# A change to a kernel

A Trainium2 kernel in Tile. Each change is traced through the code before it is run; then its result is given, and at the end why.

## The inputs

From the reference program:

~~~python
D_MODEL = 1024
BATCH = 1
SEQ = 256
DEPTH = 2
CTX_LEN = 256
GRID_W = 64
HEAD_DIM = 64
ROPE_THETA = 10000.0
EPS = 1e-6
Q_BLOCK = 128
N_BRANCH = 4
BRANCH_WIDTH = 256
A_HEADS = 4
A_KV_HEADS = 2
B_HEADS = 4
B_Q_RANK = 256
B_KV_RANK = 128
B_NOPE = 64
B_ROPE = 32
B_V = 64
C_HEADS = 4
C_KV_HEADS = 2
WINDOW = 128
WIN_BLOCK = 128
POOL_WINDOWS = (2, 4, 8, 16)
POOL_GROUPS = 4
POOL_DIM = 64
D_FF = ((8 * D_MODEL + 3 * 256 - 1) // (3 * 256)) * 256
IN_SPLITS = (A_HEADS * HEAD_DIM, A_KV_HEADS * HEAD_DIM, A_KV_HEADS * HEAD_DIM,
             B_Q_RANK, B_KV_RANK, B_ROPE,
             C_HEADS * HEAD_DIM, C_KV_HEADS * HEAD_DIM, C_KV_HEADS * HEAD_DIM,
             POOL_GROUPS * POOL_DIM, N_BRANCH * D_MODEL)
D_IN = sum(IN_SPLITS)
kernel_name = 'hybrid_prefix_diffusion_block'
_drawn_inputs = setup_inputs
def setup_inputs(seed: int = 0) -> dict:
    key = jax.random.key(seed)
    ks = iter(jax.random.split(key, 32))
    f32 = jnp.float32
    L = DEPTH
    def nrm(shape, fan_in):
        return jax.random.normal(next(ks), shape, f32) * fan_in ** -0.5
    def gain(shape, noise=0.02):
        return 1.0 + noise * jax.random.normal(next(ks), shape, f32)
    return {
        'x': jax.random.normal(next(ks), (BATCH, SEQ, D_MODEL), f32),
        'c': jax.random.normal(next(ks), (BATCH, D_MODEL), f32),
        'ctx': jax.random.normal(next(ks), (BATCH, CTX_LEN, D_MODEL), f32),
        'c_ctx': jax.random.normal(next(ks), (D_MODEL,), f32),
        'ada_w': nrm((L, D_MODEL, 6 * D_MODEL), D_MODEL),
        'ada_b': 0.02 * jax.random.normal(next(ks), (L, 6 * D_MODEL), f32),
        'mix_pre_g': gain((L, D_MODEL)),
        'mix_post_g': gain((L, D_MODEL)),
        'ffn_pre_g': gain((L, D_MODEL)),
        'ffn_post_g': gain((L, D_MODEL)),
        'w_in': nrm((L, D_MODEL, D_IN), D_MODEL),
        'a_qn_g': gain((L, HEAD_DIM)),
        'a_kn_g': gain((L, HEAD_DIM)),
        'b_qa_g': gain((L, B_Q_RANK)),
        'b_kva_g': gain((L, B_KV_RANK)),
        'b_w_qb': nrm((L, B_Q_RANK, B_HEADS * (B_NOPE + B_ROPE)), B_Q_RANK),
        'b_w_kvb': nrm((L, B_KV_RANK, B_HEADS * (B_NOPE + B_V)), B_KV_RANK),
        'c_sink': jax.random.normal(next(ks), (L, C_HEADS), f32),
        'd_w_pool': nrm((L, POOL_GROUPS, POOL_DIM, POOL_DIM), POOL_DIM),
        'd_scale': gain((L, POOL_GROUPS * POOL_DIM), 0.1),
        'w_branch': nrm((L, N_BRANCH, BRANCH_WIDTH, D_MODEL), BRANCH_WIDTH),
        'w_out': nrm((L, D_MODEL, D_MODEL), D_MODEL),
        'w_ffn1': nrm((L, D_MODEL, D_FF), D_MODEL),
        'w_ffn3': nrm((L, D_MODEL, D_FF), D_MODEL),
        'w_ffn2': nrm((L, D_FF, D_MODEL), D_FF),
    }
def setup_inputs(seed=0):
    import zlib
    import numpy as np
    out = dict(_drawn_inputs(seed))
    spreads = {}
    factors = {'mix_pre_g': 3.89,
     'mix_post_g': 3.946,
     'ffn_pre_g': 3.545,
     'ffn_post_g': 4.506,
     'a_qn_g': 8.0,
     'a_kn_g': 8.0,
     'b_qa_g': 8.0,
     'b_kva_g': 8.0,
     'c_sink': 8.0}
    for name, (base, spread) in spreads.items():
        noise = np.random.default_rng([zlib.crc32(name.encode()), seed]).standard_normal(out[name].shape)
        drawn = base * np.exp(spread * noise) if base else spread * noise
        out[name] = jnp.asarray(drawn.astype(out[name].dtype))
    for name, factor in factors.items():
        out[name] = (out[name] * factor).astype(out[name].dtype)
    return out
~~~

## The kernel

This version passes the check below. Parts that the changes do not touch are left out, as marked.

~~~python
from contextlib import ExitStack
import numpy as np
import concourse.bass as bass
import concourse.tile as tile
from concourse import mybir
F = mybir.dt.float32
R = mybir.dt.float32r
BF = mybir.dt.bfloat16
AF = mybir.ActivationFunctionType
ALU = mybir.AluOpType
AX = mybir.AxisListType
D = 1024
NK = 8
LAYERS = 2
D_FF = 2816
NF = D_FF // 128
# ... lines 17 to 22 stand in the diff
    row, col = (t // 64).astype(np.float32), (t % 64).astype(np.float32)
    def rope(rot):
        n = rot // 4
        inv = np.float32(10000.0) ** (-np.arange(n, dtype=np.float32) / np.float32(n))
        ang = np.concatenate([row[:, None] * inv, col[:, None] * inv], axis=-1).astype(np.float32)
        c, s = np.cos(ang).astype(np.float32), np.sin(ang).astype(np.float32)
        return np.concatenate([c, c, -s, s], axis=-1)
    def tok(a):
        return np.ascontiguousarray(a.reshape(2, 128, -1).transpose(1, 0, 2))
    r64, r32 = tok(rope(64)), tok(rope(32))
    pool = np.zeros((4, 256, 256), np.float32)
    for g, w in enumerate((2, 4, 8, 16)):
# ... lines 35 to 40 left out
    mask = np.zeros((128, 2, 128), np.float32)
    mask[:, 0][i[None, :] > i[:, None]] = NEG
    mask[:, 1][i[None, :] < i[:, None]] = NEG
    return {"rope64": r64, "rope32": r32, "pool": pool, "mask": mask, "ident": np.eye(128, dtype=np.float32)}
class Backbone:
    def __init__(self, tc, ctx, d):
        self.tc, self.nc, self.d = tc, tc.nc, d
        p = lambda name, bufs=1, **k: ctx.enter_context(tc.tile_pool(name=name, bufs=bufs, **k))
        self.const = p("const")
        self.wp = p("w")
        self.hp = p("h")
        self.mp = p("m")
        self.ap_ = p("ada")
        self.small = p("small", 5)
        self.psg = p("psg", 4, space=bass.MemoryType.PSUM)
        self.psa = p("psa", 4, space=bass.MemoryType.PSUM)
    def act(self, out, in_, func=AF.Copy, **k):
        return self.nc.scalar.activation(out, in_, func, **k)
    def tt(self, out, a, b, op):
        return self.nc.vector.tensor_tensor(out=out, in0=a, in1=b, op=op)
    def ts(self, out, a, s1, s2=None, op0=ALU.mult, op1=ALU.add):
        if s2 is None:
            return self.nc.vector.tensor_scalar(out=out, in0=a, scalar1=s1, scalar2=None, op0=op0)
        return self.nc.vector.tensor_scalar(out=out, in0=a, scalar1=s1, scalar2=s2, op0=op0, op1=op1)
    def stt(self, out, a, s, b, op0, op1):
        return self.nc.vector.scalar_tensor_tensor(out=out, in0=a, scalar=s, in1=b, op0=op0, op1=op1)
    def split(self, h, l, src, scale=None):
        if scale is None:
            self.act(h, src)
            self.tt(l, src, h.bitcast(F), ALU.subtract)
        else:
            self.act(h, src, scale=scale)
            self.stt(l, src, scale, h.bitcast(F), ALU.mult, ALU.subtract)
    def sm(self, n, tag):
        return self.small.tile([128, n], F, tag=tag, name=tag)
# ... lines 76 to 81 left out
    def wload(self, src, nk, n):
        raw = self.wp.tile([128, 1024], F, tag="raw", name="raw", bufs=3)
# ... lines 84 to 86 left out
        for k0 in range(0, nk, step):
            m = min(step, nk - k0)
            h = self.wp.tile([128, 512], R, tag="wh", name="wh", bufs=WB)
            l = self.wp.tile([128, 512], R, tag="wl", name="wl", bufs=WB)
            self.split(h[:, 0:m * n], l[:, 0:m * n], rv[:, k0:k0 + m].rearrange("p k n -> p (k n)"))
            out += [(h[:, i * n:(i + 1) * n], l[:, i * n:(i + 1) * n]) for i in range(m)]
        return out
    def wunit(self, w, c0, n, k0=0, nk=NK):
        v = w.rearrange("(k p) n -> p k n", p=128)
        out = []
        for k in range(k0, k0 + nk, 4):
            m = min(4, k0 + nk - k)
            out += self.wload(v[:, k:k + m, c0:c0 + n], m, n)
        return out
    def gemm(self, jobs, nk):
        for k in range(nk):
            for ps, lhs, rhs, opens in jobs:
                (ah, al), (bh, bl) = lhs[k], rhs[k]
                mm, last = self.nc.tensor.matmul, k == nk - 1
                mm(ps, ah, bh, start=k == 0 and opens, stop=False, skip_group_check=True)
                mm(ps, ah, bl, start=False, stop=False, skip_group_check=True)
                mm(ps, al, bh, start=False, stop=last, skip_group_check=True)
    def gemm1(self, ps, lhs, rhs):
        self.gemm([(ps, lhs, rhs, True)], len(lhs))
    def tr(self, out, in_):
        k = in_.shape[0]
        self.nc.tensor.transpose(out, in_, self.ident[0:k, 0:k])
    def pg(self):
        return self.psg.tile([128, 512], F, tag="g", name="g")
    def pa(self):
        return self.psa.tile([128, 512], F, tag="a", name="a")
    def setup(self):
        nc, d, c = self.nc, self.d, self.const
        t = lambda shape, name, dt=F: c.tile(shape, dt, name=name, tag=name)
        self.ident = t([128, 128], "ident")
        nc.sync.dma_start(self.ident, d["ident"])
# ... lines 123 to 129 stand in the diff
        self.mhalf = t([128, 8], "mhalf")
        nc.vector.memset(self.mhalf, -0.5)
        ps = self.pa()
        self.tr(ps[:, 0:16], cin)
        th, u = t([128, 16], "silu_t"), t([128, 16], "silu_u")
        self.cs = t([128, 2, 8], "cs")
        self.act(th, ps[:, 0:16], AF.Tanh, scale=0.5)
        self.stt(u, th, 1.0, ps[:, 0:16], ALU.add, ALU.mult)
        self.ts(self.cs.rearrange("p a b -> p (a b)"), u, 0.5)
    def setup2(self):
        nc, d, c = self.nc, self.d, self.const
        t = lambda shape, name, dt=F: c.tile(shape, dt, name=name, tag=name)
        g = nc.gpsimd.dma_start
        self.cols = []
        for l in range(LAYERS):
# ... lines 145 to 154 left out
            ps = self.pa()
            self.tr(ps[:, 0:85], vin)
            col = t([128, 85], f"cols{l}")
            self.act(col, ps[:, 0:85])
            self.cols.append(dict(mix=col[:, 0:8], ffn=col[:, 8:16], ada=col[:, 16:64], ds=col[:, 64:66],
# ... lines 160 to 165 left out
        self.mask, self.identb = t([128, 2, 128], "mask", BF), t([128, 128], "identb", BF)
        nc.vector.tensor_copy(self.mask, mf)
        nc.vector.tensor_copy(self.identb, self.ident)
    def layer_consts(self, l):
# ... lines 170 to 172 left out
        gk = t([128, 2, 64], "gk")
        g(gk[:, 0], d["a_qn_g"][l].partition_broadcast(128))
        g(gk[:, 1], d["a_kn_g"][l].partition_broadcast(128))
        self.gk = gk
        self.rg = t([128, 2, 2, 128], "rg")
        for tt in range(2):
            self.tt(self.rg[:, tt, :, 0:64], gk, self.r64[:, tt:tt + 1, 0:64].to_broadcast([128, 2, 64]), ALU.mult)
            for a, b in ((0, 32), (32, 0)):
                self.tt(self.rg[:, tt, :, 64 + a:96 + a], gk[:, :, b:b + 32],
                        self.r64[:, tt:tt + 1, 64 + a:96 + a].to_broadcast([128, 2, 32]), ALU.mult)
        self.sink, self.nsink = t([128, 4], "sink"), t([128, 4], "nsink")
        g(self.sink, d["c_sink"][l].partition_broadcast(128))
        self.ts(self.nsink, self.sink, -1.0)
        wpl = t([128, 2, 128], "wpl")
# ... lines 187 to 190 left out
        self.wpl = wpl
    def ada_first(self):
        w = self.d["ada_w"][0].rearrange("(k p) n -> p k n", p=128)
        ps = [self.pg() for _ in range(4)]
        for k in range(NK):
            for j in range(2):
                raw = self.wp.tile([128, 1024], F, tag="raw", name="raw", bufs=3)
                self.nc.sync.dma_start(raw, w[:, k, j * D:(j + 1) * D])
                for h in range(2):
                    self.nc.tensor.matmul(ps[2 * j + h][0:2], self.cs[:, :, k], raw[:, h * 512:(h + 1) * 512],
                                          start=k == 0, stop=k == NK - 1)
        out = []
        for j in range(2):
            pt = self.pa()
            v = pt[:, 0:16].rearrange("p (k s) -> p k s", s=2)
            for h in range(2):
                row = self.ap_.tile([128, 512], F, tag="acc", name="row", bufs=2)
                (self.act if h else self.nc.vector.tensor_copy)(row[0:2], ps[2 * j + h][0:2])
                for k in range(4):
                    self.tr(v[:, 4 * h + k], row[0:2, k * 128:(k + 1) * 128])
            out.append(v)
        return out
    def ada_cols(self, l, j, streams):
        out = {s: self.const.tile([128, NK], F, tag=f"ada{l}{j}{s}", name="adac") for s in streams}
        self.mod.update({(l, j, s): out[s] for s in streams})
        w = self.d["ada_w"][l].rearrange("(k p) n -> p k n", p=128)
# ... lines 217 to 243 stand in the diff
        sc = self.mod[l, o + 1, s]
        self.stt(sc, sc, 1.0, self.cols[l][which], ALU.add, ALU.mult)
        return sc, self.mod[l, o, s]
    def gate_rows(self, l, which, streams):
        out = {}
        j, post = {"mix": (2, "mixp"), "ffn": (5, "ffnp")}[which]
        for s in streams:
            g = out[s] = self.tp.tile([128, D], F, tag="G", name="G", bufs=2)
            col = self.mod[l, j, s]
            self.tt(col, col, self.cols[l][post], ALU.mult)
            parts = [self.small.tile([128, NK], dt, tag="gc" + n, name="gc" + n) for dt, n in ((R, "h"), (R, "l"))]
            self.split(parts[0], parts[1], col)
            for h in range(2):
                ps = self.pa()
                for i, p in enumerate(parts):
                    dg = self.wp.tile([128, 512], R, tag="wl" if i else "wh", name="dg", bufs=WB)
                    for k in range(4):
                        self.ts(dg[:, k * 128:(k + 1) * 128], self.ident, p[:, 4 * h + k:4 * h + k + 1].bitcast(F))
                    self.nc.tensor.matmul(ps, self.onesr, dg, start=i == 0, stop=i == 1)
                self.act(g[:, h * 512:h * 512 + 512], ps)
        return out
    def prenorm(self, s, xt, ab, h):
        a, b = ab
        xs = []
        for x in xt:
            ss, sq = self.sm(1, "ssn"), self.tp.tile([128, D], F, tag="sq", name="sq", bufs=1)
            self.act(sq, x, AF.Square, accum_out=ss)
            r = self.rstd(ss, 1, D, "n")
            y = self.tp.tile([128, D], F, tag="xs", name="xs", bufs=2)
            self.ts(y, x, r)
            xs.append(y)
        c = slice(s * 256, s * 256 + 256)
        for k in range(0, NK, 2):
            ps = self.pa()
            for i in range(2):
                for t in range(2):
                    self.tr(ps[:, i * 256 + t * 128:i * 256 + (t + 1) * 128], xs[t][:, (k + i) * 128:(k + i + 1) * 128])
            for i in range(2):
                t = self.tp.tile([128, 256], F, tag="hm", name="hm", bufs=2)
                self.act(t, ps[:, i * 256:(i + 1) * 256], AF.Identity, scale=a[:, k + i:k + i + 1], bias=b[:, k + i:k + i + 1])
                self.split(h[k + i][0][:, c], h[k + i][1][:, c], t)
    def h_tiles(self, name):
        return [tuple(self.hp.tile([128, 512], R, tag="h", name=name, bufs=16) for _ in range(2)) for _ in range(NK)]
    def cols_of(self, h, c):
        return [(a[:, c], b[:, c]) for a, b in h]
# ... lines 289 to 295 stand in the diff
            jobs = []
            for s in grp:
                ps = self.pg()
                for t in range(2):
                    out[s, t] = ps[:, 256 * t:256 * t + n]
                    jobs.append((out[s, t], self.cols_of(h, self.tok(s, t)), w, t == 0))
            self.gemm(jobs, nk)
# ... lines 303 to 329 stand in the diff
                sq = self.qp.tile([128, 6, 64], F, tag="zt", name="zsq", bufs=2)
                self.tt(sq[:, 0:n], zz, zz, ALU.mult)
                ss = self.sm(8, "ssq")
                self.nc.vector.reduce_sum(ss[:, 0:n], sq[:, 0:n], axis=AX.X)
                r = self.rstd(ss[:, 0:n], n, 64, "q")
                self.tt(zz, zz, r.unsqueeze(2).to_broadcast([128, n, 64]), ALU.mult)
                if s == 1:
                    for a, b, j in ((h0, 4, 0), (4, 6, 1)):
                        if b > a:
                            self.tt(z[:, a:b], z[:, a:b], self.gk[:, j:j + 1].to_broadcast([128, b - a, 64]), ALU.mult)
# ... lines 340 to 368 stand in the diff
        t2 = self.qp.tile([128, 6, 64], F, tag="zt", name="zt", bufs=2)
        for a, b, tab in parts:
            w = b - a
            bc = lambda x, m: x.to_broadcast([128, w, m])
            self.tt(t2[:, a:b, 0:h], z[:, a:b, h:n], bc(tab[:, :, n:n + h], h), ALU.mult)
            self.tt(t2[:, a:b, h:n], z[:, a:b, 0:h], bc(tab[:, :, n + h:2 * n], h), ALU.mult)
# ... lines 375 to 453 stand in the diff
        bw = self.group().rearrange("p a b -> p (a b)")
        wq = [bw[:, 768 * i:768 * i + 768].rearrange("p (k n) -> p k n", k=2) for i in range(2)]
        wk = [bw[:, 1536 + 512 * i:2048 + 512 * i] for i in range(2)]
        raw = self.wp.tile([128, 1024], F, tag="raw", name="raw", bufs=3)
        vq = raw[:, 0:768].rearrange("p (k n) -> p k n", k=2)
        nc.sync.dma_start(vq, self.d["b_w_qb"][l].rearrange("(k p) n -> p k n", p=128))
        for k in range(2):
            x = vq[:, k].rearrange("p (h e) -> p h e", h=4)
            for (a, b), (o, n) in (((0, 64), (0, 256)), ((64, 96), (256, 128))):
                y = [w[:, k, o:o + n].rearrange("p (h e) -> p h e", h=4) for w in wq]
                self.split(y[0], y[1], x[:, :, a:b])
        raw = self.wp.tile([128, 1024], F, tag="raw", name="raw", bufs=3)
        nc.sync.dma_start(raw[:, 0:512], self.d["b_w_kvb"][l])
        x = raw[:, 0:512].rearrange("p (h e) -> p h e", h=4)
        for i in range(2):
            y = [w[:, 256 * i:256 * i + 256].rearrange("p (h e) -> p h e", h=4) for w in wk]
            self.split(y[0], y[1], x[:, :, 64 * i:64 * i + 64])
        qT4 = self.group()
        kvT = self.qp.tile([128, 2, 512], R, tag="kvT", name="kvT")
        qT = [(qT4[:, 0], qT4[:, 1]), (qT4[:, 2], qT4[:, 3]), (kvT[:, 0], kvT[:, 1])]
        def latent(ps, n, s, t, slot):
            sq = self.qp.tile([128, 256], F, tag="zt", name="lsq", bufs=2)
            ss = self.sm(1, "ssl")
            self.act(sq[:, 0:n], ps[:, 0:n], AF.Square, accum_out=ss)
            r = self.rstd(ss, 1, n, "l")
            y = self.qp.tile([128, 256], F, tag="of", name="zl", bufs=2)
            self.act(y[:, 0:n], ps[:, 0:n], scale=r)
# ... lines 481 to 554 stand in the diff
                ps = self.pa()
                for e in range(2):
                    g = 2 * pair + e
                    for t in range(2):
                        nc.tensor.matmul(ps[64 * e:64 * e + 64, 0:256], u[s, t][:, g * 64:g * 64 + 64], bv[:, g, t],
                                         start=t == 0, stop=t == 1)
                pm = self.qp.tile([128, 256], F, tag="of", name="pm", bufs=2)
                self.act(pm, ps[:, 0:256])
                ps = self.pa()
                nc.tensor.matmul(ps[:, 0:256], self.wpl[:, pair], pm, start=True, stop=True)
                self.split(ot[0][:, pair, c], ot[1][:, pair, c], ps[:, 0:256], scale=self.cols[l]["ds"][:, pair:pair + 1])
    def gates(self, l, b, hs, streams, ot, m, first, mT):
        n = 256 * len(streams)
        ns = [(x[:, 0:n], y[:, 0:n]) for x, y in hs]
        on = [(ot[0][:, k, 0:n], ot[1][:, k, 0:n]) for k in range(2)]
        fs = lambda w, f: [(x[:, f * 128:f * 128 + 128], y[:, f * 128:f * 128 + 128]) for x, y in w]
        for cb in range(4):
# ... lines 572 to 577 stand in the diff
                self.act(th[f], pl[f][:, 0:n], AF.Tanh, scale=0.5)
            wb = self.wunit(self.d["w_branch"][l, b], cb * 256, 256, 0, 2)
            pp = [self.pg() for _ in range(2)]
            self.gemm([(pp[f][:, 0:n], fs(wb, f), on, True) for f in range(2)], 2)
            for f in range(2):
                ft = 2 * cb + f
                mm = m[ft]
                if first:
                    self.stt(mm, th[f], 1.0, pp[f][:, 0:n], ALU.add, ALU.mult)
                else:
                    self.stt(th[f], th[f], 1.0, pp[f][:, 0:n], ALU.add, ALU.mult)
# ... lines 589 to 594 stand in the diff
        r = self.rstd(ss, 1, D, "p")
        self.stt(y, y, r, g, ALU.mult, ALU.mult)
        self.tt(x, x, y, ALU.add)
    def mixer(self, l, xs, hs, streams):
        tc = self.tc
# ... lines 600 to 621 stand in the diff
            ab2 = {s: self.ab(l, "ffn", s) for s in streams}
            ys = {(s, t): self.tp.tile([128, D], F, tag="y", name="y", bufs=4) for s in streams for t in range(2)}
            ssp = {k: self.sm(4, "sspp") for k in ys}
            for cb in range(4):
                w = self.wunit(self.d["w_out"][l], cb * 256, 256)
                c = slice(cb * 256, cb * 256 + 256)
                order = [streams] if cb < 3 else [(s,) for s in streams]
                for k, ps in self.tok_gemm(mT, w, 256, order, NK).items():
                    sq = self.tp.tile([128, 256], F, tag="sq2", name="sq2", bufs=2)
                    self.act(ys[k][:, c], ps)
                    self.act(sq, ps, AF.Square, accum_out=ssp[k][:, cb:cb + 1])
            h2 = self.h_tiles("h2")
# ... lines 634 to 640 left out
    def load_x(self, s):
        src = self.d["ctx" if s else "x"][0]
        out = []
        for t in range(2):
            x = self.mp.tile([128, D], F, tag="m", name="x", bufs=4)
# ... lines 646 to 648 left out
    def ffn(self, l, xs, h2, streams, last):
# ... lines 650 to 665 left out
        for f0 in (0, half):
            G = []
            for fb in range(f0, f0 + half, 2):
                nf = min(2, f0 + half - fb)
                pss = []
# ... lines 671 to 707 left out
    def run(self):
        tc = self.tc
        self.setup()
        self.mod = {}
        first = self.ada_first()
        self.setup2()
        for j in range(2):
            for s in range(2):
                c = self.mod[0, j, s] = self.const.tile([128, NK], F, tag=f"ada0{j}{s}", name="adac")
                self.tt(c, first[j][:, :, s], self.cols[0]["ada"][:, j * NK:(j + 1) * NK], ALU.add)
        xs = {}
        for l in range(LAYERS):
            last = l == LAYERS - 1
            streams = (0,) if last else (0, 1)
            with ExitStack() as st:
                self.tp = st.enter_context(tc.tile_pool(name=f"pre{l}", bufs=1))
                self.layer_consts(l)
                hs = self.h_tiles("h1")
                for s in range(2):
                    if l == 0:
                        xs[s] = self.load_x(s)
                    self.prenorm(s, xs[s], self.ab(l, "mix", s), hs)
                if l == 0:
                    for j in range(2, 6):
                        for _ in self.ada_cols(0, j, (0, 1)):
                            pass
            h2 = self.mixer(l, xs, hs, streams)
            self.ffn(l, xs, h2, streams, last)
# ... lines 736 to 753 left out
~~~

## The check

Each version is built for the chip and then run in the instruction-level simulator with its race detector on. The run must end, and the outputs must be finite and agree with the reference within bounds. A version can fail by a data race, a semaphore race, a deadlock, NaN or inf, wrong values, a read of memory that it has not written, or a refusal by the build. The simulator fills memory that was never written with NaN and refuses most reads of bytes that still belong to an earlier tile. Tile gives a tile its slot at its first write; tiles of one tag take their slots in the order in which the code first writes them, while other ready work may be reordered; a deadlock over slots is found when the kernel is built. The race detector takes semaphore waits and drains, with what follows from them, as order. Queue order serves between TensorE's matmuls and transposes, except in the row-tile case below; on another engine it does not order a compute instruction's write after an earlier compute instruction's read, whatever the distance. It also counts as data races, when nothing orders them, two engines on one PSUM bank and 32-partition quadrant, reads included; two matmuls from different row tiles of one tiling mode into one bank and quadrant; and two Pool instructions in which different Q7 cores both read or both write the same 16 partitions, the cores being counted from each operand's start partition. A wait on an engine's compute instruction covers its earlier compute instructions. Most reads of SBUF or PSUM bytes last written under another tensor's name are refused, padding included.

## Change 1, to the kernel above

~~~diff
--- before.py
+++ after.py
@@ -17,6 +17,9 @@
 C_QA, C_KA, C_QBA, C_KVBA, C_QC, C_KC, C_U, C_G = 0, 256, 512, 768, 928, 1184, 1440, 1696
 EPS = 1e-6
 WB = 5
+GB = 4
+PB = 2
+FILL = (3.2, 1.8)
 NEG = -1e30
 def shape_tables():
     t = np.arange(256)
@@ -123,7 +126,7 @@
         cin = t([16, 128], "cin")
         nc.sync.dma_start(cin[0:8], d["c"].rearrange("o (k p) -> (o k) p", p=128))
         nc.sync.dma_start(cin[8:16], d["c_ctx"].rearrange("(k p) -> k p", p=128))
-        ones = t([128, 128], "ones")
+        ones = self.ones = t([128, 128], "ones")
         nc.vector.memset(ones, 1.0)
         self.onesr = t([128, 128], "onesr", R)
         self.act(self.onesr, ones)
@@ -217,27 +220,21 @@
         for h in range(2):
             c = slice(j * D + h * 512, j * D + h * 512 + 512)
             acc = {s: self.ap_.tile([128, 512], F, tag="acc", name="acc", bufs=2) for s in streams}
-            for k in range(0, NK, 2):
-                raw = self.ap_.tile([128, 2, 512], F, tag="araw", name="araw", bufs=2)
-                self.nc.gpsimd.dma_start(raw, w[:, k:k + 2, c])
-                for i in range(2):
-                    for s in streams:
-                        if k + i == 0:
-                            self.ts(acc[s], raw[:, i], self.cs[:, s, 0:1])
-                        else:
-                            self.stt(acc[s], raw[:, i], self.cs[:, s, k + i:k + i + 1], acc[s], ALU.mult, ALU.add)
+            for k in range(NK):
+                raw = self.ap_.tile([128, 512], F, tag="araw", name="araw", bufs=3)
+                self.nc.gpsimd.dma_start(raw, w[:, k, c])
+                for s in streams:
+                    if k == 0:
+                        self.ts(acc[s], raw, self.cs[:, s, 0:1])
+                    else:
+                        self.stt(acc[s], raw, self.cs[:, s, k:k + 1], acc[s], ALU.mult, ALU.add)
             for s in streams:
-                hh = self.wp.tile([128, 512], R, tag="wh", name="ah", bufs=WB)
-                ll = self.wp.tile([128, 512], R, tag="wl", name="al", bufs=WB)
-                self.split(hh, ll, acc[s])
                 ps = self.pa()
                 for k in range(4):
-                    for i, x in enumerate((hh, ll)):
-                        self.nc.tensor.matmul(ps[:, 2 * k:2 * k + 2], x[:, k * 128:(k + 1) * 128], self.onesr[:, 0:2],
-                                              start=i == 0, stop=i == 1)
-                v = ps[:, 0:8].rearrange("p (k e) -> p k e", e=2)[:, :, 0]
+                    self.nc.tensor.matmul(ps[:, k:k + 1], acc[s][:, k * 128:(k + 1) * 128], self.ones[:, 0:1],
+                                          start=True, stop=True)
                 o = j * NK + 4 * h
-                self.tt(out[s][:, 4 * h:4 * h + 4], v, self.cols[l]["ada"][:, o:o + 4], ALU.add)
+                self.tt(out[s][:, 4 * h:4 * h + 4], ps[:, 0:4], self.cols[l]["ada"][:, o:o + 4], ALU.add)
             yield
     def ab(self, l, which, s):
         o = {"mix": 0, "ffn": 3}[which]
@@ -289,7 +286,7 @@
     def tok(self, s, t):
         return slice(s * 256 + t * 128, s * 256 + t * 128 + 128)
     def group(self):
-        return self.qp.tile([128, 5, 512], R, tag="grp", name="grp", bufs=4)
+        return self.qp.tile([128, 5, 512], R, tag="grp", name="grp", bufs=GB)
     def tok_gemm(self, h, w, n, order, nk):
         out = {}
         for grp in order:
@@ -303,27 +300,23 @@
         return out
     def z_unit(self, l, c0, n, hs, streams):
         w = self.wunit(self.d["w_in"][l], c0, n)
-        for (s, t), ps in self.tok_gemm(hs, w, n, [streams], NK).items():
-            yield s, t, ps
+        return self.tok_gemm(hs, w, n, [streams], NK).items()
     def put_v(self, grps, s, t, ps):
         o = (2 * s + t) * 128
         for g, grp in enumerate(grps):
             v = grp[:, 4, o:o + 128]
             self.split(v[:, 0:64], v[:, 64:128], ps[:, g])
-    def qk_gqa(self, l, kind, cq, hs, ln):
-        streams = (0, 1)
-        zq = {}
-        for s, t, ps in self.z_unit(l, cq, 256, hs, streams if l < LAYERS - 1 else (0,)):
-            z = zq[s, t] = self.qp.tile([128, 6, 64], F, tag="zq", name="zq", bufs=5)
-            self.act(z[:, 0:4].rearrange("p a b -> p (a b)"), ps)
+    def z_gqa(self, l, kind, cq, hs, qs):
+        zq = {(s, t): self.qp.tile([128, 6, 64], F, tag="zq", name="zq", bufs=4) for s in (0, 1) for t in range(2)}
+        for (s, t), ps in self.z_unit(l, cq, 256, hs, qs):
+            self.act(zq[s, t][:, 0:4].rearrange("p a b -> p (a b)"), ps)
+        yield 5.2 * len(qs)
         grps = [self.group() for _ in range(2)]
-        for s, t, ps in self.z_unit(l, cq + 256, 256, hs, streams):
-            if (s, t) not in zq:
-                zq[s, t] = self.qp.tile([128, 6, 64], F, tag="zq", name="zq", bufs=5)
+        for (s, t), ps in self.z_unit(l, cq + 256, 256, hs, (0, 1)):
             z = zq[s, t]
             self.act(z[:, 4:6].rearrange("p a b -> p (a b)"), ps[:, 0:128])
             self.put_v(grps, s, t, ps[:, 128:256].rearrange("p (g d) -> p g d", g=2))
-            h0 = 0 if (l < LAYERS - 1 or s == 0) else 4
+            h0 = 0 if s in qs else 4
             zz = z[:, h0:6]
             n = 6 - h0
             if kind == "A":
@@ -340,29 +333,27 @@
             if s == 0:
                 parts = ((0, 4, self.rg[:, t, 0:1]), (4, 6, self.rg[:, t, 1:2])) if kind == "A" else ((0, 6, self.r64[:, t:t + 1]),)
                 self.rope(z, parts, 64)
-        for s in streams:
+        yield 10.4
+        self.zq, self.grps = zq, grps
+    def qk_gqa(self, qs):
+        zq, grps = self.zq, self.grps
+        pss = {}
+        for b in (2, 0, 1):
             ps = self.pa()
-            has_q = l < LAYERS - 1 or s == 0
-            blocks = ([0, 1] if has_q else []) + [2]
-            pss = {}
-            for b in blocks:
-                if b in (0, 2):
-                    ps = self.pa()
-                pss[b] = ps[:, 256 * (b % 2):256 * (b % 2) + 256]
+            for s in (qs if b < 2 else (0, 1)):
                 for t in range(2):
-                    self.tr(pss[b][:, t * 128:(t + 1) * 128], zq[s, t][:, 2 * b:2 * b + 2].rearrange("p a b -> p (a b)"))
-            c = slice(s * 256, s * 256 + 256)
-            for g in range(2):
-                grp = grps[g]
-                k = pss[2][64 * g:64 * g + 64]
-                for o in (0, 64):
-                    self.split(grp[o:o + 64, 2, c], grp[o:o + 64, 3, c], k)
-                if has_q:
-                    q0, q1 = pss[g][0:64], pss[g][64:128]
-                    self.act(grp[0:64, 0, c], q0)
-                    self.tt(grp[64:128, 0, c], q0, grp[0:64, 0, c].bitcast(F), ALU.subtract)
-                    self.act(grp[64:128, 1, c], q1)
-                    self.tt(grp[0:64, 1, c], q1, grp[64:128, 1, c].bitcast(F), ALU.subtract)
+                    self.tr(ps[:, self.tok(s, t)], zq[s, t][:, 2 * b:2 * b + 2].rearrange("p a b -> p (a b)"))
+            if b == 2:
+                for g in range(2):
+                    for o in (0, 64):
+                        self.split(grps[g][o:o + 64, 2], grps[g][o:o + 64, 3], ps[64 * g:64 * g + 64])
+            else:
+                n = 256 * len(qs)
+                grp, q0, q1 = grps[b], ps[0:64, 0:n], ps[64:128, 0:n]
+                self.act(grp[0:64, 0, 0:n], q0)
+                self.tt(grp[64:128, 0, 0:n], q0, grp[0:64, 0, 0:n].bitcast(F), ALU.subtract)
+                self.act(grp[64:128, 1, 0:n], q1)
+                self.tt(grp[0:64, 1, 0:n], q1, grp[64:128, 1, 0:n].bitcast(F), ALU.subtract)
         return grps
     def rope(self, z, parts, n):
         h = n // 2
@@ -375,79 +366,97 @@
             self.tt(z[:, a:b, 0:n], z[:, a:b, 0:n], bc(tab[:, :, 0:n], n), ALU.mult)
         a, b = parts[0][0], parts[-1][1]
         self.tt(z[:, a:b, 0:n], z[:, a:b, 0:n], t2[:, a:b, 0:n], ALU.add)
-    def scores_gqa(self, ps, grp, a, qc, kc):
-        q, r = grp[:, a], slice(64 * a, 64 * a + 64)
+    def scores(self, kind, grp, a, qc, kc):
+        if kind == "B":
+            q = lambda i: grp[0:96, i, qc]
+            k = lambda i: grp[0:96, 2 + i, kc]
+            return [(q(0), k(0)), (q(0), k(1)), (q(1), k(0))]
+        r = slice(64 * a, 64 * a + 64)
         return [(grp[:, a, qc], grp[:, 2, kc]), (grp[r, a, qc], grp[r, 3, kc])]
-    def scores_mla(self, ps, grp, a, qc, kc):
-        q = lambda i: grp[0:96, i, qc]
-        k = lambda i: grp[0:96, 2 + i, kc]
-        return [(q(0), k(0)), (q(0), k(1)), (q(1), k(0))]
-    def attend(self, kind, grp, a, head, s, scale):
+    def soft(self, kind, grp, a, head, s, qt):
         nc = self.nc
-        kts = [2, 3] if s else [0, 1, 2, 3]
+        scale = 96 ** -0.5 if kind == "B" else 0.125
         kc = slice(256, 512) if s else slice(0, 512)
-        nk = 128 * len(kts)
-        pth = self.qp.tile([128, 4, 256], R, tag="pth", name="pth", bufs=2)
-        ptl = self.qp.tile([128, 4, 256], R, tag="ptl", name="ptl", bufs=2)
-        for qt in range(2):
+        nk = kc.stop - kc.start
+        ps = self.pa()
+        mms = self.scores(kind, grp, a, self.tok(s, qt), kc)
+        masked = kind == "C" and s == 0
+        for i, (x, y) in enumerate(mms):
+            nc.tensor.matmul(ps[:, 0:nk], x, y, start=i == 0, stop=i == len(mms) - 1 and not masked)
+        if masked:
+            m0 = 128 - 128 * qt
+            nc.tensor.matmul(ps[:, m0:m0 + 128], self.identb, self.mask[:, qt], start=False, stop=True)
+        nm = self.sm(1, "nm")
+        nc.vector.reduce_max(nm, ps[:, 0:nk], axis=AX.X)
+        if kind == "C":
+            self.ts(nm, nm, -scale, self.nsink[:, head:head + 1], ALU.mult, ALU.min)
+        else:
+            self.ts(nm, nm, -scale)
+        p = self.qp.tile([128, 512], F, tag="p", name="p", bufs=PB)[:, 0:nk]
+        sm = self.sm(1, "sume")
+        self.act(p, ps[:, 0:nk], AF.Exp, scale=scale, bias=nm, accum_out=sm)
+        if kind == "C":
+            e = self.sm(1, "esink")
+            self.act(e, self.sink[:, head:head + 1], AF.Exp, bias=nm)
+            self.tt(sm, sm, e, ALU.add)
+        ri = self.sm(1, "rinv")
+        nc.vector.reciprocal(ri, sm)
+        self.ts(p, p, ri)
+        return p
+    def attend(self, kind, heads, ot, streams):
+        nc = self.nc
+        units = [(i, s, qt) for s in streams for i in range(len(heads)) for qt in range(2)]
+        f = {}
+        def turn(u, p):
+            i, s, qt = u
+            nkt = p.shape[1] // 128
+            if qt == 0:
+                self.pt = [self.qp.tile([128, 4, 256], R, tag=n, name=n, bufs=2) for n in ("pth", "ptl")]
             ps = self.pa()
-            o = s * 256 + qt * 128
-            qc = slice(o, o + 128)
-            mms = (self.scores_mla if kind == "B" else self.scores_gqa)(ps, grp, a, qc, kc)
-            masked = kind == "C" and s == 0
-            for i, (x, y) in enumerate(mms):
-                nc.tensor.matmul(ps[:, 0:nk], x, y, start=i == 0, stop=i == len(mms) - 1 and not masked)
-            if masked:
-                m0 = 128 - 128 * qt
-                nc.tensor.matmul(ps[:, m0:m0 + 128], self.identb, self.mask[:, qt], start=False, stop=True)
-            nm = self.sm(1, "nm")
-            nc.vector.reduce_max(nm, ps[:, 0:nk], axis=AX.X)
-            if kind == "C":
-                self.ts(nm, nm, -scale, self.nsink[:, head:head + 1], ALU.mult, ALU.min)
-            else:
-                self.ts(nm, nm, -scale)
-            p = self.qp.tile([128, 512], F, tag="p", name="p", bufs=2)
-            sm = self.sm(1, "sume")
-            self.act(p[:, 0:nk], ps[:, 0:nk], AF.Exp, scale=scale, bias=nm, accum_out=sm)
-            if kind == "C":
-                e = self.sm(1, "esink")
-                self.act(e, self.sink[:, head:head + 1], AF.Exp, bias=nm)
-                self.tt(sm, sm, e, ALU.add)
-            ri = self.sm(1, "rinv")
-            nc.vector.reciprocal(ri, sm)
-            self.ts(p[:, 0:nk], p[:, 0:nk], ri)
-            pt = self.pa()
-            for i in range(len(kts)):
-                self.tr(pt[:, i * 128:(i + 1) * 128], p[:, i * 128:(i + 1) * 128])
-            v = pt[:, 0:nk].rearrange("p (k q) -> p k q", q=128)
+            for k in range(nkt):
+                self.tr(ps[:, k * 128:(k + 1) * 128], p[:, k * 128:(k + 1) * 128])
             w = slice(qt * 128, qt * 128 + 128)
-            self.split(pth[:, 0:len(kts), w], ptl[:, 0:len(kts), w], v)
-        po = self.pa()
-        n = len(kts)
-        for j, pt in enumerate((pth, ptl)):
-            for i, kt in enumerate(kts):
-                nc.tensor.matmul(po[:, 0:256], grp[:, 4, kt * 128:kt * 128 + 128], pt[:, i], start=j == 0 and i == 0,
-                                 stop=j == 1 and i == n - 1)
-        return po
-    def branch_heads(self, kind, heads, ot, streams, scale):
-        for pair in range(len(heads) // 2):
-            for s in streams:
-                f = self.qp.tile([128, 256], F, tag="of", name="of", bufs=2)
-                for e in range(2):
-                    grp, a, head = heads[2 * pair + e]
-                    po = self.attend(kind, grp, a, head, s, scale)
-                    r = slice(64 * e, 64 * e + 64)
-                    self.act(f[r], po[64:128, 0:256])
-                    self.tt(f[r], po[0:64, 0:256], f[r], ALU.add)
+            self.split(self.pt[0][:, 0:nkt, w], self.pt[1][:, 0:nkt, w], ps[:, 0:nkt * 128].rearrange("p (k q) -> p k q", q=128))
+            return self.pt
+        def values(u, pt):
+            i, s, qt = u
+            grp, a, head = heads[i]
+            kts = (2, 3) if s else (0, 1, 2, 3)
+            po = self.pa()
+            n = len(kts)
+            for j in range(2):
+                for k in range(n):
+                    nc.tensor.matmul(po[:, 0:256], grp[:, 4, kts[k] * 128:kts[k] * 128 + 128], pt[j][:, k],
+                                     start=j == 0 and k == 0, stop=j == 1 and k == n - 1)
+            e = head % 2
+            if e == 0:
+                f[s] = self.qp.tile([128, 256], F, tag="of", name="of", bufs=2)
+            r = slice(64 * e, 64 * e + 64)
+            self.act(f[s][r], po[64:128, 0:256])
+            self.tt(f[s][r], po[0:64, 0:256], f[s][r], ALU.add)
+            if e == 1:
                 c = slice(s * 256, s * 256 + 256)
-                ch = heads[2 * pair][2] // 2
-                self.split(ot[0][:, ch, c], ot[1][:, ch, c], f)
+                self.split(ot[0][:, head // 2, c], ot[1][:, head // 2, c], f[s])
+        ps = {}
+        late = None
+        for j in range(len(units) + 1):
+            if j < len(units):
+                i, s, qt = units[j]
+                grp, a, head = heads[i]
+                ps[j] = self.soft(kind, grp, a, head, s, qt)
+            if late:
+                values(*late)
+                late = None
+            if j:
+                u = units[j - 1]
+                pt = turn(u, ps.pop(j - 1))
+                if u[2] == 1:
+                    late = (u, pt)
+                yield FILL[u[1]]
+        values(*late)
     def o_tiles(self):
         return [self.qp.tile([128, 2, 512], R, tag="o", name="o", bufs=4) for _ in range(2)]
-    def branch_gqa(self, l, kind, cq, hs, streams, ot):
-        grps = self.qk_gqa(l, kind, cq, hs, None)
-        self.branch_heads(kind, [(grps[h // 2], h % 2, h) for h in range(4)], ot, streams, 0.125)
-    def branch_mla(self, l, hs, streams, ot):
+    def z_mla(self, l, hs, qs):
         nc = self.nc
         both = (0, 1)
         cols = self.cols[l]
@@ -481,74 +490,71 @@
             pt = self.pa()
             for k in range(n // 128):
                 self.tr(pt[:, k * 128:(k + 1) * 128], y[:, k * 128:(k + 1) * 128])
-            c = slice(s * 256 + t * 128, s * 256 + t * 128 + 128)
+            c = self.tok(s, t)
             for k in range(n // 128):
                 g = cols["qa"][:, k:k + 1] if n == 256 else cols["kva"]
                 self.split(qT[slot + k][0][:, c], qT[slot + k][1][:, c], pt[:, k * 128:(k + 1) * 128], scale=g)
-        for s, t, ps in self.z_unit(l, C_QBA, 256, hs, streams):
+        for (s, t), ps in self.z_unit(l, C_QBA, 256, hs, qs):
             latent(ps, 256, s, t, 0)
         zr = {}
-        for s, t, ps in self.z_unit(l, C_KVBA, 160, hs, both):
+        for (s, t), ps in self.z_unit(l, C_KVBA, 160, hs, both):
             latent(ps, 128, s, t, 2)
             z = zr[s, t] = self.qp.tile([128, 5, 32], F, tag="zr", name="zr", bufs=4)
             self.act(z[:, 4], ps[:, 128:160])
         lat = lambda slot, c: (qT[slot][0][:, c], qT[slot][1][:, c])
         for s in both:
             for t in range(2):
-                c = slice(s * 256 + t * 128, s * 256 + t * 128 + 128)
                 z = zr[s, t]
-                if s in streams:
+                if s in qs:
                     ps = self.pg()
-                    self.gemm1(ps[:, 0:128], [lat(k, c) for k in range(2)], [(wq[0][:, k, 256:384], wq[1][:, k, 256:384]) for k in range(2)])
+                    self.gemm1(ps[:, 0:128], [lat(k, self.tok(s, t)) for k in range(2)],
+                               [(wq[0][:, k, 256:384], wq[1][:, k, 256:384]) for k in range(2)])
                     self.act(z[:, 0:4].rearrange("p a b -> p (a b)"), ps[:, 0:128])
                 if s == 0:
                     self.rope(z, ((0, 5, self.r32[:, t:t + 1]),), 32)
-        heads = []
-        ptr = {}
-        for s in both:
-            pt = self.pa()
+        self.mla = wq, wk, lat, zr
+    def qk_mla(self, pair, qs):
+        wq, wk, lat, zr = self.mla
+        grps = [self.group() for _ in range(2)]
+        m = slice(pair * 128, pair * 128 + 128)
+        n = 256 * len(qs)
+        pq, pk = self.pa(), self.pa()
+        self.gemm1(pq[:, 0:n], [(wq[0][:, k, m], wq[1][:, k, m]) for k in range(2)], [lat(k, slice(0, n)) for k in range(2)])
+        for e in range(2):
+            self.split(grps[e][0:64, 0, 0:n], grps[e][0:64, 1, 0:n], pq[64 * e:64 * e + 64, 0:n])
+        self.gemm1(pk, [(wk[0][:, m], wk[1][:, m])], [lat(2, slice(0, 512))])
+        for e in range(2):
+            self.split(grps[e][0:64, 2], grps[e][0:64, 3], pk[64 * e:64 * e + 64])
+        pq, pk = self.pa(), self.pa()
+        for s in (0, 1):
             for t in range(2):
-                if s in streams:
-                    self.tr(pt[:, t * 128:t * 128 + 128], zr[s, t][:, 0:4].rearrange("p a b -> p (a b)"))
-                self.tr(pt[0:32, 256 + t * 128:256 + t * 128 + 128], zr[s, t][:, 4])
-            ptr[s] = pt
-        for pair in range(2):
-            grps = [self.group() for _ in range(2)]
-            m = slice(pair * 128, pair * 128 + 128)
-            for s in both:
-                c = slice(s * 256, s * 256 + 256)
-                if s in streams:
-                    ps = self.pg()
-                    self.gemm1(ps[:, 0:256], [(wq[0][:, k, m], wq[1][:, k, m]) for k in range(2)], [lat(k, c) for k in range(2)])
-                    for e in range(2):
-                        g, hd = grps[e], 2 * pair + e
-                        self.split(g[0:64, 0, c], g[0:64, 1, c], ps[64 * e:64 * e + 64, 0:256])
-                        rq = ptr[s][32 * hd:32 * hd + 32, 0:256]
-                        self.split(g[64:96, 0, c], g[64:96, 1, c], rq)
-                ps = self.pg()
-                self.gemm1(ps[:, 0:256], [(wk[0][:, m], wk[1][:, m])], [lat(2, c)])
-                for e in range(2):
-                    g = grps[e]
-                    self.split(g[0:64, 2, c], g[0:64, 3, c], ps[64 * e:64 * e + 64, 0:256])
-                    rk = ptr[s][0:32, 256:512]
-                    self.split(g[64:96, 2, c], g[64:96, 3, c], rk)
-                for t in range(2):
-                    ct = slice(s * 256 + t * 128, s * 256 + t * 128 + 128)
-                    ps = self.pg()
-                    vm = slice(256 + pair * 128, 256 + pair * 128 + 128)
-                    self.gemm1(ps[:, 0:128], [lat(2, ct)], [(wk[0][:, vm], wk[1][:, vm])])
-                    self.put_v(grps, s, t, ps[:, 0:128].rearrange("p (g d) -> p g d", g=2))
-            heads += [(grps[e], 0, 2 * pair + e) for e in range(2)]
-            self.branch_heads("B", heads[-2:], ot, streams, 96 ** -0.5)
-    def branch_pool(self, l, hs, streams, ot):
+                if s in qs:
+                    self.tr(pq[0:64, self.tok(s, t)], zr[s, t][:, 2 * pair:2 * pair + 2].rearrange("p a b -> p (a b)"))
+                self.tr(pk[0:32, self.tok(s, t)], zr[s, t][:, 4])
+        for e in range(2):
+            g = grps[e]
+            self.split(g[64:96, 0, 0:n], g[64:96, 1, 0:n], pq[32 * e:32 * e + 32, 0:n])
+            self.split(g[64:96, 2], g[64:96, 3], pk[0:32])
+        vm = slice(256 + pair * 128, 256 + pair * 128 + 128)
+        ps = self.pa()
+        for s in (0, 1):
+            for t in range(2):
+                c = self.tok(s, t)
+                self.gemm([(ps[:, c], [lat(2, c)], [(wk[0][:, vm], wk[1][:, vm])], s + t == 0)], 1)
+                self.put_v(grps, s, t, ps[:, c].rearrange("p (g d) -> p g d", g=2))
+        return [(grps[e], 0, 2 * pair + e) for e in range(2)]
+    def z_pool(self, l, hs, streams):
+        band = self.qp.tile([128, 5, 512], F, tag="grp", name="band", bufs=GB)
+        bv = band.rearrange("p a b -> p (a b)")[:, 0:2048].rearrange("p (g t n) -> p g t n", g=4, t=2)
+        self.nc.gpsimd.dma_start(bv, self.d["pool"])
+        u = {}
+        for (s, t), ps in self.z_unit(l, C_U, 256, hs, streams):
+            u[s, t] = self.qp.tile([128, 256], F, tag="zq", name="u", bufs=4)
+            self.act(u[s, t], ps)
+        self.u = u, bv
+    def pool(self, l, streams, ot):
         nc = self.nc
-        band = self.qp.tile([128, 5, 512], F, tag="grp", name="band", bufs=4)
-        bv = band.rearrange("p a b -> p (a b)")[:, 0:2048].rearrange("p (g t n) -> p g t n", g=4, t=2)
-        nc.gpsimd.dma_start(bv, self.d["pool"])
-        u = {}
-        for s, t, ps in self.z_unit(l, C_U, 256, hs, streams):
-            u[s, t] = self.qp.tile([128, 256], F, tag="zq", name="u", bufs=5)
-            self.act(u[s, t], ps)
+        u, bv = self.u
         for s in streams:
             c = slice(s * 256, s * 256 + 256)
             for pair in range(2):
@@ -572,6 +578,7 @@
             wg = self.wunit(self.d["w_in"][l], C_G + b * D + cb * 256, 256)
             pl = [self.pg() for _ in range(2)]
             self.gemm([(pl[f][:, 0:n], fs(wg, f), ns, True) for f in range(2)], NK)
+            yield 5.2 * len(streams)
             th = []
             for f in range(2):
                 th.append(self.qp.tile([128, 512], F, tag="th", name="th", bufs=3)[:, 0:n])
@@ -589,6 +596,7 @@
                     self.tt(mm, mm, th[f], ALU.add)
                     if mT is not None:
                         self.split(mT[ft][0][:, 0:n], mT[ft][1][:, 0:n], mm, scale=0.5)
+            yield 1.3 * len(streams)
     def postnorm(self, y, ssp, nss, x, g):
         ss = self.sm(1, "ssp")
         self.nc.vector.reduce_sum(ss, ssp[:, 0:nss], axis=AX.X)
@@ -600,22 +608,55 @@
         with ExitStack() as st:
             self.qp = self.tp = st.enter_context(tc.tile_pool(name=f"mix{l}", bufs=1))
             ots = {}
-            ots["D"] = self.o_tiles()
-            self.branch_pool(l, hs, streams, ots["D"])
-            ots["A"] = self.o_tiles()
-            self.branch_gqa(l, "A", C_QA, hs, streams, ots["A"])
             n = 256 * len(streams)
-            m = [self.mp.tile([128, D], F, tag="m", name="m", bufs=4) for _ in range(NK * n // D)]
-            m = [m[f * n // D][:, f * n % D:f * n % D + n] for f in range(NK)]
+            m, mT = [], []
+            def fill():
+                for j, (b, name) in enumerate(((3, "D"), (0, "A"), (1, "B"), (2, "C"))):
+                    while name not in done:
+                        yield None
+                    if not m:
+                        t = [self.mp.tile([128, D], F, tag="m", name="m", bufs=4) for _ in range(NK * n // D)]
+                        m.extend(t[f * n // D][:, f * n % D:f * n % D + n] for f in range(NK))
+                    if j == 3:
+                        mT.extend(self.h_tiles("mT"))
+                    yield from self.gates(l, b, hs, streams, ots[name], m, j == 0, mT if j == 3 else None)
+            done, gen, left = set(), fill(), [0.0]
+            def run(main):
+                for t in main:
+                    left[0] += t
+                    while left[0] > 0:
+                        c = next(gen)
+                        if c is None:
+                            break
+                        left[0] -= c
+            def drain(g):
+                for _ in g:
+                    pass
+            def heads(grps, hs_):
+                return [(grps[h // 2], h % 2, h) for h in hs_]
+            for x in "DA":
+                ots[x] = self.o_tiles()
+            self.z_pool(l, hs, streams)
+            drain(self.z_gqa(l, "A", C_QA, hs, streams))
+            ga = self.qk_gqa(streams)
+            self.pool(l, streams, ots["D"])
+            done.add("D")
+            self.z_mla(l, hs, streams)
+            run(self.attend("A", heads(ga, (0, 1)), ots["A"], streams))
+            b0 = self.qk_mla(0, streams)
+            run(self.attend("A", heads(ga, (2, 3)), ots["A"], streams))
+            done.add("A")
             ots["B"] = self.o_tiles()
-            self.branch_mla(l, hs, streams, ots["B"])
+            run(self.attend("B", b0, ots["B"], streams))
+            b1 = self.qk_mla(1, streams)
+            drain(self.z_gqa(l, "C", C_QC, hs, streams))
+            run(self.attend("B", b1, ots["B"], streams))
+            done.add("B")
+            gc = self.qk_gqa(streams)
             ots["C"] = self.o_tiles()
-            self.branch_gqa(l, "C", C_QC, hs, streams, ots["C"])
-            self.gates(l, 3, hs, streams, ots["D"], m, True, None)
-            self.gates(l, 0, hs, streams, ots["A"], m, False, None)
-            self.gates(l, 1, hs, streams, ots["B"], m, False, None)
-            mT = self.h_tiles("mT")
-            self.gates(l, 2, hs, streams, ots["C"], m, False, mT)
+            run(self.attend("C", heads(gc, range(4)), ots["C"], streams))
+            done.add("C")
+            drain(gen)
         with ExitStack() as st:
             self.tp = st.enter_context(tc.tile_pool(name=f"out{l}", bufs=1))
             g1 = self.gate_rows(l, "mix", streams)
~~~

### Trace

1. The hunks in order.
- Constants `GB = 4`, `PB = 2`, `FILL` are added.
- `ones` becomes `self.ones`.
- `ada_cols`: `araw` goes from [128,2,512] x 2 to [128,512] x 3; the split and the `wh`/`wl` tiles go; fp32 matmuls write `ps[:, k:k + 1]`.
- `group()` takes `bufs=GB`.
- `z_unit` returns items; `z_gqa` is split from `qk_gqa`; tag `zq` goes from 5 buffers to 4.
- `qk_gqa` transposes both streams into one `pa` tile per block.
- `scores`, `soft` and `attend` (with `turn`, `values`, `late`) replace the per-head attend.
- `z_mla` and `qk_mla` are split; `qk_mla` works in `pa` tiles and writes two `grp` tiles.
- `z_pool` and `pool` are split; `u` stays on tag `zq`, now `bufs=4`.
- `gates` becomes a generator; `mixer` interleaves branches and gates.

2. `ada_cols`. `self.ones` is fp32 and is written in `setup` by `nc.vector.memset(ones, 1.0)`, before use. The stationary operand is `acc[s][:, k*128:(k+1)*128]`, also fp32, and the output is one column, `ps[:, k:k+1]`, on 128 partitions. Each of four matmuls has `start=True, stop=True`. By the Trainium skill's PSUM page, a first matmul clears written bits over the whole bank but no data. Nothing accumulates here, so columns 0 to 3 survive. The add reads `ps[:, 0:4]`, all written. `araw` in bytes: 2 x 4096 becomes 3 x 2048, so space shrinks. For k=0 `ts` writes `acc`, k=1..7 add to it. Closed.

3. `attend`, order of tiles. Take `heads` of length 2, streams (0,1): 8 units. At j=0 `soft` gives p0; at j=1 `soft` gives p1, then `turn` transposes p0. Two `p` tiles are alive, which PB=2 holds. At j=2 p2 needs p0's slot, whose reader `turn` came in j=1. At j=2 `turn` of unit 1 (qt=1) sets `late`; at j=3 `values` runs before `turn` of unit 2. The last trip, j=8, turns unit 7 and sets `late`; the closing `values(*late)` consumes it. `f[s]` is made at an even head, finished at the odd one. `self.pt` columns w = 0:128 and 128:256 are both written before `values`. Closed.

4. `qk_mla` operands. The rope transposes take 64 columns of `zr[s,t][:, 2*pair:2*pair+2]` to `pq[0:64]`, head e at partitions 32e. `split` reads 32 partitions starting at 0 or 32 and writes 64:96. Shapes agree. The value gemm opens only at `s + t == 0`, so the other three column ranges find cleared bits and overwrite. Closed as to values.

5. Tag `zq`, question: what is live when `z_gqa` first writes? In layer 0, `streams` is (0,1). `mixer` calls `self.z_pool(...)`, then `drain(self.z_gqa(l, "A", ...))`, then `ga = self.qk_gqa(streams)`, then `self.pool(...)`.
- `z_pool` makes `u[s, t] = self.qp.tile([128, 256], F, tag="zq", name="u", bufs=4)` for (0,0), (0,1), (1,0), (1,1), each written by `self.act(u[s, t], ps)`. All four slots of `zq` are then held.
- `pool` reads them: `nc.tensor.matmul(ps[64 * e:64 * e + 64, 0:256], u[s, t][:, ...], bv[:, g, t], ...)`. Each u stays until that read has run.
- `z_gqa` makes four more on the same pool and tag: `tag="zq", name="zq", bufs=4`. The tile call takes no slot, but the first write, `self.act(zq[s, t][:, 0:4]..., ps)`, needs one. That is a fifth tile for four slots, so it must follow `pool`'s matmuls.

6. Can `pool`'s matmuls be brought forward? They need `ps = self.pa()`, tag `a`. In code order `qk_gqa` comes first and writes three `a` tiles, for b = 2, 0, 1, through `self.tr(ps[:, self.tok(s, t)], zq[s, t][...])`. The first of these reads `zq[0,0]`. Tiles of a tag are first written in code order, so `pool`'s first `a` tile follows the three of `qk_gqa`, however many of the 4 buffers are free.
The cycle: the write of `zq[0,0]` waits for the release of a `u`; that release waits for `pool`'s matmul; that matmul's tile waits its turn behind `qk_gqa`'s first `a` tile; that transpose waits for `zq[0,0]`. Nothing outside releases a `zq` slot. The gate filler has not started, as `run` is first called later. This cycle does not depend on the schedule.
In layer 1, `streams` is (0,), so `u` takes two slots and `zq` needs four more: six for four, the same shape.

7. Tag `grp` with `GB = 4`, taken separately. Order of first writes: `band`, gA0, gA1, `bw`, `qT4`. `pool` releases `band`, and `qT4` takes its slot. After `attend("A", heads(ga, (0, 1)))`, gA0 is free, since `grps[h // 2]` is 0 for h=0,1. `qk_mla(0)` then asks for two: the first gets gA0's slot. The second finds gA1 (read by heads 2, 3 later), `bw` and `qT4` (both read by `qk_mla(1)` through `wq, wk, lat`) in the others.
It waits for gA1, whose last readers are in `attend("A", heads(ga, (2, 3)))`, after `qk_mla(0)`. Those need `a` tiles. `qk_mla(0)` holds its first `pq`, `pk` and second `pq`, `pk`, each unreleased until the split into `grps[1]`: 4 of 4 `a` buffers. The value tile `ps` is a fifth and stands before `soft`'s tiles in order. That is a second cycle, met later.

8. Other places. `gates` as a generator is always drained by `drain(gen)`; `next(gen)` yields None while the branch is not in `done`, so `run` breaks without exhausting it. `ots[x]` is set before use. `wh`/`wl` use in the gates lies within their tags. In `qk_gqa`, q halves are read at 0:64 and 64:128 and written at the crossed partitions, legal starts. The remaining lines of `pool` between its header and its `ps = self.pa()` are all printed, so the read of `u` is not in doubt.

9. Weighing. Operands, shapes and PSUM bits close; space does not grow in the tags seen. Two slot cycles remain, `u` against `zq` (layer 0, first) and `grp` (in `qk_mla(0)`). The first is certain on every schedule, as it rests on tag order and four slots. Slot deadlocks are found when the kernel is built, before any value or race can be seen. The forecast is a deadlock.

Verdict before the run: it deadlocks (chance of passing: 4 in 100).

### Result

The version deadlocked.

~~~text
DeadlockException: Deadlock detected!
Tile wpl_9502 (needed by I-9503, InstMemset from kernel.py::190) is waiting for a slot of tag 'wpl' (without tag= or offset=, a tile's tag is its name) of pool 'const' (bufs=1); all of that tag's slots are held by wpl_253.
Tile gk_9488 (needed by I-9489, InstDMACopy from kernel.py::177) is waiting for a slot of tag 'gk' (without tag= or offset=, a tile's tag is its name) of pool 'const' (bufs=1); all of that tag's slots are held by gk_239.
Tile sink_9498 (needed by I-9500, InstDMACopy from kernel.py::187) is waiting for a slot of tag 'sink' (without tag= or offset=, a tile's tag is its name) of pool 'const' (bufs=1); all of that tag's slots are held by sink_249.
Tile zq_937 (needed by I-1059, InstActivation from kernel.py::61) is waiting for a slot of tag 'zq' (without tag= or offset=, a tile's tag is its name) of pool 'mix0' (bufs=4); all of that tag's slots are held by u_929, u_931, u_933, u_935.
Tile g_1373 (needed by I-1375, InstMatmult from kernel.py::109) is waiting for a slot of tag 'g' (without tag= or offset=, a tile's tag is its name) of pool 'psg' (bufs=4); all of that tag's slots are held by g_1085, g_1086, g_961, g_962.
Tile raw_1545 (needed by I-1546, InstDMACopy from kernel.py::88) is waiting for a slot of tag 'raw' (without tag= or offset=, a tile's tag is its name) of pool 'w' (bufs=3); all of that tag's slots are held by raw_1335, raw_1345, raw_1535.
Tile wh_1541 (needed by I-1543, InstActivation from kernel.py::61) is waiting for a slot of tag 'wh' (without tag= or offset=, a tile's tag is its name) of pool 'w' (bufs=5); all of that tag's slots are held by wh_1355, wh_1359, wh_1365, wh_1369, wh_1537.
Tile acc_6272 (needed by I-6276, InstTensorScalarPtr from kernel.py::66) is waiting for a slot of tag 'acc' (without tag= or offset=, a tile's tag is its name) of pool 'ada' (bufs=2); all of that tag's slots are held by acc_6002, acc_6003.
[cut]
~~~

## Trying a fix

Step 6 found it, on step 5's count: zq_937 waits on tag 'zq' of mix0, held by u_929, u_931, u_933, u_935. `pool` must precede `z_gqa`. Step 7's `grp` cycle needs `qk_mla(0)` after heads 2 and 3. Reordering needs no extra slots. The message is cut.

~~~diff
--- before.py
+++ after.py
@@ -638,12 +638,12 @@
                 ots[x] = self.o_tiles()
             self.z_pool(l, hs, streams)
+            self.pool(l, streams, ots["D"])
+            done.add("D")
             drain(self.z_gqa(l, "A", C_QA, hs, streams))
             ga = self.qk_gqa(streams)
-            self.pool(l, streams, ots["D"])
-            done.add("D")
             self.z_mla(l, hs, streams)
             run(self.attend("A", heads(ga, (0, 1)), ots["A"], streams))
+            run(self.attend("A", heads(ga, (2, 3)), ots["A"], streams))
             b0 = self.qk_mla(0, streams)
-            run(self.attend("A", heads(ga, (2, 3)), ots["A"], streams))
             done.add("A")
             ots["B"] = self.o_tiles()
~~~

Each u is now read before the first `zq` write, and `qk_mla(0)` finds `bw` and `qT4` live with two slots free. For tag `o`, the D gates cost 52 in layer 0, and 52.8 has been yielded before B's first output write. With the gate generator suspended, two `g` tiles are live and `z_gqa` adds two: four of four. No space is added. Left-out lines and unseen races remain the risk. Chance of passing: 82 in 100.

The patched version passed the check.

The run confirms that the build finds no deadlock and that the check's other tests hold; it was not run on a chip. The patch cures the fault. It gives up the A projection between `z_pool` and `pool`, and `qk_mla(0)` between A's two head pairs. "`pool` must precede `z_gqa`" is too strong: further slots for `u` would also break that circle, if space allows. In the same way, the `grp` circle does not need `qk_mla(0)` after heads 2 and 3: a fifth `grp` slot would break it, if space allows. The move of heads 2 and 3 was not tested alone.

## Why change 1 failed

The rule is in the check's text: a tile gets its slot at its first write, and tiles of one tag are first written in code order. A consumer queued behind work that waits for its own release can never come forward. The original kernel put `u` and the `zq` tiles on the one tag `zq` too, but `branch_pool` wrote and read `u` in one call, before `branch_gqa`.

On a chip. The build stops while the instructions are being ordered, so no program exists and nothing reaches a chip.

The trace in hindsight. The forecast of a deadlock was right, and steps 5 and 6 decided it. One line of step 6 is false: layer 1 is not the same shape. There `u` holds two slots, `zq[0,0]` and `zq[0,1]` get the other two, and the first writes of all three `a` tiles of `qk_gqa` need only those. The fourth `a` buffer is then open to `pool`, so this cycle is not forced in layer 1; the verdict rests on layer 0. Step 7's second cycle, on `grp`, holds when recounted: gA1, `bw` and `qT4` keep three of four slots while `qk_mla(0)` needs two. No run tested it alone, and the patched version does not have it. The trace did not weigh tag `o`, whose slots for B are freed by the gates of D.

To carry over. When a change splits a producer from its consumer and moves other work between them, count for each shared tag the tiles live at that point, and check whether the consumer's own tiles, in any tag, are queued behind the work that waits.
